# A change to a kernel

A Trainium2 kernel in raw Bass. Each change is traced through the code before it is run; then its result is given, and at the end why.

## The inputs

From the reference program:

~~~python
D_MODEL = 1024
BATCH = 1
SEQ = 256
DEPTH = 2
N_EVEN = (DEPTH + 1) // 2
N_ODD = DEPTH // 2
A_QK_DIM = 64
A_V_DIM = 2 * A_QK_DIM
A_WIDTH = D_MODEL // 2
A_HEADS = A_WIDTH // A_V_DIM
ROPE_DIM = A_QK_DIM // 4
ROPE_THETA = 500000.0
Q_BLOCK = 128
B_WIDTH = D_MODEL // 2
B_HEADS = 8
B_HEAD_DIM = B_WIDTH // B_HEADS
CONV_WIDTH = 4
LRU_C = 8.0
IN_WIDTH = 3 * A_WIDTH + 2 * B_WIDTH
POOL_WINDOWS = (2, 4, 8, 16)
POOL_GROUPS = len(POOL_WINDOWS)
POOL_GROUP_DIM = D_MODEL // POOL_GROUPS
FFN_DIM = 2816
N_EXPERTS = 8
TOP_K = 2
EXPERT_DIM = 3584
NORM_EPS = 1e-6
SUBLN_EPS = 1e-5
DEPTH_2 = 1
GRID_W = 64
CTX_LEN = 256
CHUNK = 64
F_TINY = 1e-30
DN_HEADS = 4
DN_DK = 128
DN_DV = 128
DN_QK = DN_HEADS * DN_DK
DN_V = DN_HEADS * DN_DV
CONV_K = 3
HG_HEADS = 4
HG_DK = 128
HG_DV = 128
HG_K = HG_HEADS * HG_DK
HG_V = HG_HEADS * HG_DV
N_GROUPS = 4
EXPERTS_PER_GROUP = 8
N_EXPERTS_2 = N_GROUPS * EXPERTS_PER_GROUP
TOP_K_IN_GROUP = 2
D_EXPERT = D_MODEL // 2
MOE_BLOCK = 128
def setup_inputs(seed=0):
    out = dict(first_inputs(seed))
    for name, value in second_inputs(seed + 1).items():
        if name != "x":
            out[name + "_2"] = value
    return out
def setup_inputs(seed=0):
    import zlib
    import numpy as np
    out = dict(_drawn_inputs(seed))
    spreads = {}
    factors = {'rg_ba': 8.0,
     'rg_bx': 8.0,
     'ctx_2': 4.888,
     'c_ctx_2': 8.0,
     'b_ada_2': 3.017,
     'g_mix_2': 8.0,
     'g_ffn_2': 5.401,
     'g_final_2': 7.408,
     'dn_norm_g_2': 8.0,
     'hg_norm_g_2': 8.0,
     'b_router_grp_2': 8.0,
     'b_router_exp_2': 35.772}
    for name, (base, spread) in spreads.items():
        noise = np.random.default_rng([zlib.crc32(name.encode()), seed]).standard_normal(out[name].shape)
        drawn = base * np.exp(spread * noise) if base else spread * noise
        out[name] = jnp.asarray(drawn.astype(out[name].dtype))
    for name, factor in factors.items():
        out[name] = (out[name] * factor).astype(out[name].dtype)
    return out
~~~

## The kernel

This version passes the check below. Parts that the changes do not touch are left out, as marked.

~~~python
import math
from contextlib import ExitStack
import numpy as np
import concourse.bass as bass
from concourse import mybir
F32 = mybir.dt.float32
ALU = mybir.AluOpType
ACT = mybir.ActivationFunctionType
AX = mybir.AxisListType
P = 128
D = 1024
KC = D // P
S = 256
NT = S // P
H = 4
EPS = 1e-6
# ... lines 17 to 20 left out
UW = 512
# ... lines 22 to 27 left out
C_ID, C_ONE, C_LE, C_GE, C_IOTA = 0, 128, 256, 384, 512
# ... lines 29 to 37 left out
    at, out = 0, {}
# ... lines 39 to 42 left out
OFF_A, NA = row_offsets(ROWS_A)
OFF_B, NB = row_offsets(ROWS_B)
# ... lines 45 to 52 stand in the diff
        ("Sg_sum", 1), ("attX_sum", 1), ("og_sum", 1), ("f_proj", 1), ("hz_proj", 1), ("gate_proj", 1),
        ("kdT_ready", 1), ("Sg_sum", 1), ("attX_sum", 1), ("og_sum", 1), ("o_ss", 1), ("gate_proj", 3), ("br", 8),
        ("grow_sum", 1), ("y2_ready", 2), ("grow_sum", 1), ("logits_ready", 1), ("rank2_sum", 1)],
    "ve_mixer1": [("eps_ready", 1), ("cols_ready", 1), ("lam_dot", 1), ("nl_ready", 1), ("qk_copied", 4),
# ... lines 57 to 63 stand in the diff
        ("qF_ready", 1)],
    "ve_hgrn2": [("y_gated", 1), ("lb_shift", 1), ("kk_ready", 1), ("f_parts", 1), ("gg_ready", 1), ("kd_ready", 1),
        ("hv_ready", 1), ("qe_ready", 1), ("Sg_ready", 1), ("attX_ready", 1), ("og_ready", 1), ("kk_ready", 1),
# ... lines 67 to 73 stand in the diff
        ("kTok_ready", 1), ("q_sq", 1), ("q_rs", 1)],
# ... lines 75 to 79 left out
def constants():
# ... lines 81 to 104 left out
    band = np.zeros((S, 4, S), np.float32)
# ... lines 106 to 110 left out
def build(nc, ins, out):
    ctx = ExitStack()
    with ctx:
# ... lines 114 to 128 left out
        def inc(name):
            if name not in shared:
                return sem(name)
            k = emitted[name] = emitted.get(name, 0) + 1
            group, value = place[name, k]
            emitted[group] = emitted.get(group, 0) + 1
            assert emitted[group] == value, (name, k)
            return sem(group)
        def at(name, value):
            if name not in shared:
                return sem(name), value
            group, total = place[name, value]
            return sem(group), total
        def sb(name, shape):
            return ctx.enter_context(nc.sbuf_tensor(name, shape, F32))
        ring = sb("ring", [P, NSLOT, SLOT])
        res = sb("res", [P, NT, D])
# ... lines 146 to 155 left out
        ps = ctx.enter_context(nc.psum_tensor("ps", [P, 8, 512], F32))
# ... lines 157 to 180 left out
        def bank(b, *dims):
            v = ps[:, b, :]
            if len(dims) == 2:
                v = ps[:, b, 0:dims[0] * dims[1]].rearrange("p (a b) -> p a b", a=dims[0])
            return v
        ident = table[:, C_ID:C_ID + P]
# ... lines 187 to 193 left out
        def colA(name, i=0, n=1):
            o = OFF_A[name][0] + i
            return pA[:, o:o + n]
# ... lines 197 to 199 left out
        def over(ap, n):
            shape = list(ap.shape)
            return ap[..., None].to_broadcast(shape + [n])
        def rep(ap, m):
            return ap[:, None, :].to_broadcast([P, m, ap.shape[-1]])
        xn = area(0, NT, D)
# ... lines 206 to 229 left out
        hTx = hT[:, :, 0:S]
# ... lines 231 to 233 left out
        poolT = area(5120, KC, S)
# ... lines 235 to 249 left out
        facc = area(7168, NT, D)
        ss, ms, lnv, rstd = sm(NT), sm(NT), sm(NT), sm(NT)
        lamv = area(16924, 4, 64)
        lams = sm(8)
# ... lines 254 to 267 left out
        mod = sm(48, 2)
        scT = [v[:, :].rearrange("p (k c) -> p k c", c=32) for v in (rowsA, rowsB)]
        gA, gC, gM = sm(KC), sm(KC), sm(KC)
# ... lines 271 to 277 left out
        hTc = hT[:, :, S:2 * S]
        cres = facc
        fgrow = area(15360, D)
# ... lines 281 to 324 left out
        frow = area(16384, D)
        dg2 = area(17408, KC, P)
        glrow = area(10240, D)
# ... lines 328 to 341 left out
        plan = [("win%d" % i, *cols("w_in_even", 512 * i), done)
                for i, done in enumerate((("qk_proj", 2), ("qk_proj", 4), ("v_proj", 1), ("xb_proj", 1), ("gb_proj", 1)))]
        plan += [("ada%d" % i, *cols("w_ada_2", 512 * i), ("ada", i // 4 + 1)) for i in range(12)]
        plan += [("wout%d" % i, *cols("w_out_even", 512 * i), ("y_ready", i + 1)) for i in range(2)]
        FU = [(u * UW, min(UW, FFN - u * UW)) for u in range(-(-FFN // UW))]
        for u, (f0, n) in enumerate(FU):
            seen = (f0 + n) // P
            plan += [("fg%d" % u, *cols("ffn_wg", f0, n), ("gu_ready", seen)),
# ... lines 350 to 356 stand in the diff
        U1 = F1 // UW
        UNITS = E1 * U1
        number = {e[0]: i for i, e in enumerate(plan)}
        COL = {"k": 512, "v": 1024, "q": 0, "zd": 1536, "hq": 2064, "f0": 2576, "hi": 3600, "f1": 3088, "hz": 4112,
               "gd0": 4624, "gd1": 5136, "gh0": 5648, "gh1": 6160}
        READ = {"k": ("S_ready", 8), "v": ("S_ready", 8), "q": ("S_ready", 8), "zd": ("zd_proj", 1), "hq": ("hq_proj", 1),
                "hi": ("hi_proj", 1), "f0": ("f_proj", 1), "f1": ("f_proj", 2), "hz": ("hz_proj", 1),
                "gd0": ("gate_proj", 1), "gd1": ("gate_proj", 2), "gh0": ("gate_proj", 3), "gh1": ("gate_proj", 4)}
# ... lines 365 to 394 left out
        def _(sp):
            def load(i, before):
                _, src, k, n, _ = entry(i)
# ... lines 398 to 403 left out
            def stream_units(x, R, first):
                def fetch(t, e, w, j):
                    s_ = 3 * (w % 2) + t
                    name, k = (("moe_wg", KC), ("moe_wu", KC), ("moe_wd", 4))[t]
                    src = ins[name][0][e, :, j * UW:(j + 1) * UW] if t < 2 else ins[name][0][e, j * UW:(j + 1) * UW, :]
# ... lines 409 to 448 left out
            def stream_pairs(x, R, first):
                def load_pair(p, need):
                    for part, w in enumerate([ins[n][0] for n in ("w_exp_gate_2", "w_exp_up_2", "w_exp_down_2")]):
                        if part == 0 and need is not None:
                            sp.wait_ge(*at("m2_g", need))
                        if part == 1 and need is not None:
                            sp.wait_ge(*at("m2_u", need))
                        if part == 2 and need is not None:
                            sp.wait_ge(*at("m2_dn", need))
                        for j in range(2):
                            s_ = 3 * j + part
                            if first[s_] and need is None:
                                sp.wait_ge(*at(first[s_][0], first[s_][1]))
                            dst = ring[:, s_, :].rearrange("p (k n) -> p k n", k=KC if part < 2 else 4)
# ... lines 463 to 468 left out
            def overflow_pairs():
                sp.wait_ge(*at("rounds2_ready", 1))
                rounds = sp.value_load(rounds_i[1][0:1, 0:1], min_val=1, max_val=8)
                with sp.If(rounds > 1):
                    sp.wait_ge(*at("m2_dn", PAIRS))
                    with sp.Fori(1, rounds) as r:
                        stream_pairs("x", r * PAIRS, [None] * NSLOT)
                        sp.wait_ge(*at("m2_dn", r * PAIRS + PAIRS))
                        sp.sem_inc(sem("rounds_streamed"), 1)
            before = [None] * NSLOT
            for i in range(len(plan)):
                if i == 1:
                    sp.wait_ge(*at("rows_in", 16 * (len(ROWS_A) + len(ROWS_B))))
                    sp.wait_ge(*at("x_in", 16))
                    sp.wait_ge(*at("table_in", 16))
                load(i, before[i % NSLOT])
                before[i % NSLOT] = plan[i][4]
# ... lines 486 to 488 left out
            for i in range(P2, M2):
                load(i, before[i % NSLOT])
# ... lines 491 to 499 stand in the diff
            def take(name):
                i = number[name]
                _, src, k, n, _ = entry(i)
# ... lines 503 to 522 left out
            def ada_cols(g):
# ... lines 524 to 526 left out
                for m in range(4):
                    last = nc.tensor.transpose(ps[:, (7, 4, 7)[g], m * P:(m + 1) * P], modrow[:, g % 2, m * P:(m + 1) * P], ident)
# ... lines 529 to 534 stand in the diff
                                                   xn[:, t, c * P:(c + 1) * P], ident)
                    if c % 2:
                        last.then_inc(inc("xnT_ready"), 1)
# ... lines 538 to 544 left out
            def units_round(x, R):
# ... lines 546 to 570 left out
                def expert(e, b, n0, h0):
                    x_ = xgT[:, b, 0:KC * C1].rearrange("p (k c) -> p k c", k=KC)
# ... lines 573 to 619 left out
            def pairs_round(x, R):
# ... lines 621 to 645 left out
                def pair(p, b):
                    x_ = xgT[:, b, :].rearrange("p (k c) -> p k c", k=KC)
# ... lines 648 to 690 left out
            def routed_units():
# ... lines 692 to 695 left out
                chain(ps[:, 7, 2 * E:3 * E], [(ones, seli[:, 0, 0:E]), (ones, seli[:, 1, 0:E])]).then_inc(inc("rank1_sum"), 1)
# ... lines 697 to 704 left out
            norm_T(0)
            pe.wait_ge(*at("rows_in", 16 * (len(ROWS_A) + len(ROWS_B))))
# ... lines 707 to 712 stand in the diff
                for m in range(4):
                    last = chain(ps[:, b + m // 2, (m % 2) * S:(m % 2 + 1) * S],
                                 [(w[:, k, m * P:(m + 1) * P], hTx[:, k, :]) for k in range(KC)])
# ... lines 716 to 737 left out
            for qt in range(NT):
# ... lines 739 to 758 left out
                last.then_inc(inc("wT_ready"), 1)
# ... lines 760 to 763 left out
                last.then_inc(inc("o_ready"), 1)
# ... lines 765 to 770 left out
                last.then_inc(inc("oT_ready"), 1)
# ... lines 772 to 778 left out
            last.then_inc(inc("gates_ready"), 1)
            ada_cols(2)
            pe.wait_ge(*at("mod_part", 3))
            for part in range(2):
                if part:
                    pe.wait_ge(*at("rec_ready", 1))
                for n in range(2):
# ... lines 786 to 790 left out
                    if part:
# ... lines 792 to 797 stand in the diff
                    u, j = chunks[n]
                    if j == 0:
                        g_, u_ = take("fg%d" % u), take("fu%d" % u)
                    last = mlp_up(g_, u_, j, n, S, hTx)
                if n >= 1:
# ... lines 803 to 805 left out
                    for t in range(NT):
                        for c in range(2):
                            last = mm(ps[:, 4 + 2 * t + c, :], actb[:, (n - 1) % 4, t * P:(t + 1) * P],
# ... lines 809 to 830 stand in the diff
            last.then_inc(inc("logits_ready"), 1)
            routed_units()
            w = take("k")
            pe.wait_ge(*at("res_ready", 4))
            for m in range(4):
# ... lines 836 to 841 stand in the diff
            w = take("v")
# ... lines 843 to 941 left out
            def value(s_, d):
# ... lines 943 to 1099 left out
            pe.wait_ge(*at("dg_ready", 1))
# ... lines 1101 to 1105 left out
            for n in range(2):
                w = take("wo%d" % n)
                for t in range(NT):
                    last = chain(ps[:, 4 + 2 * n + t, :], [(mg[:, k, t * P:(t + 1) * P], w[:, k, :]) for k in range(KC)])
                last.then_inc(inc("y2_ready"), 1)
            pe.wait_ge(*at("grow_ready", 1))
            pe.wait_ge(*at("dg_ready", 2))
            norm_T(5, 7)
            for i in range(2):
# ... lines 1115 to 1120 stand in the diff
            last.then_inc(inc("logits_ready"), 1)
            routed_pairs()
        @block.vector
        def _(ve):
            V = nc.vector
            def done(ins_, name="ve_step"):
                count[name] = count.get(name, 0) + 1
                ins_.then_inc(inc(name), 1)
                ve.wait_ge(*at(name, count[name]))
            def norm(i, src=res):
# ... lines 1131 to 1148 stand in the diff
                nT[0] += 1
                done(last, name)
            def top(E, lg_, m, oh):
                done(V.tensor_reduce(m, lg_, AX.X, ALU.max))
                done(V.tensor_tensor(oh, lg_, over(m, E), ALU.is_equal))
# ... lines 1154 to 1320 left out
            for qt in range(NT):
# ... lines 1322 to 1341 left out
                ve.wait_ge(*at("o_ready", qt + 1))
# ... lines 1343 to 1349 left out
                ve.wait_ge(*at("oT_ready", qt + 1))
# ... lines 1351 to 1359 left out
            done(V.tensor_tensor(gt, gt, gbF, ALU.mult), "gelu_in")
            ve.wait_ge(*at("rg_sig", 1))
            done(V.tensor_tensor(rg_r, rg_r, over(nl3, S), ALU.mult), "log_a")
# ... lines 1363 to 1366 left out
            done(V.tensor_scalar(rg_u, rg_u, -1.0, 0.0, ALU.mult, ALU.max), "one_minus")
# ... lines 1368 to 1374 left out
            done(V.scalar_tensor_tensor(mixT[:, 4:8, :], rg_h, 0.5, gel, ALU.mult, ALU.mult), "rec_ready")
            for n in range(2):
                ve.wait_ge(*at("y_ready", n + 1))
# ... lines 1378 to 1383 stand in the diff
            NFC = FFN // P
# ... lines 1385 to 1390 left out
            for t in range(NT):
# ... lines 1392 to 1414 stand in the diff
            norm_modulate(hTc, gC, mod[:, 0:8, 1], "hTc_ready")
            norm(4)
            norm_copy(2, colA("ln_ffn_odd", 0, 8))
            ve.wait_ge(*at("logits_ready", 1))
            done(V.tensor_copy(lgt[:, :, 0:E1], ps[:, 6, 0:NT * E1].rearrange("p (t e) -> p t e", t=NT)))
            route(1, E1, C1, lgt[:, :, 0:E1], None)
            gain = colA("ln_ffn_odd", 0, 8)
            def copy1(x_):
                C = C1
                for b in range(2):
                    last = V.tensor_tensor(x_[:, 4 * b:4 * b + 4, :], bank(5 + b, 4, C), over(gain[:, 4 * b:4 * b + 4], C), ALU.mult)
# ... lines 1426 to 1436 stand in the diff
            done(V.memset(xraw[:, :, :, S + 1:S + 2], 0.0))
            def conv(dst, c0, n):
                for m in range(4):
                    last = V.tensor_scalar(dst(m), xraw[:, m, 0:n, 0:S], colB("dn_conv_2", c0 + m), None, ALU.mult)
# ... lines 1441 to 1526 left out
            def value(s_, d):
# ... lines 1528 to 1649 left out
            for c in range(4):
                ve.wait_ge(*at("br", c + 1))
                gate = gd0[:, 2 * c:2 * c + 2, :] if c < 2 else sgt[:, 2 * c:2 * c + 2, :]
                done(V.tensor_tensor(mg[:, 2 * c:2 * c + 2, :], bank(4 + c, 2, S), gate, ALU.mult), "br_read")
            for c in range(4):
# ... lines 1655 to 1660 stand in the diff
                for t in range(NT):
                    done(V.tensor_tensor(sgt[:, 2 * (2 * n + t):2 * (2 * n + t) + 2, :], bank(4 + 2 * n + t, 2, S),
# ... lines 1663 to 1672 stand in the diff
            done(V.tensor_tensor(lg36, ps[:, 6, 0:NT * 36].rearrange("p (t e) -> p t e", t=NT), rep(brt, NT), ALU.add))
# ... lines 1674 to 1676 left out
            done(V.tensor_tensor(gdf, grp, over(gmx, 4), ALU.subtract), "grp_shift")
# ... lines 1678 to 1687 left out
            def copy2(x_):
                C = P
                for b in range(2):
                    for k in range(4):
                        c = 4 * b + k
                        last = V.tensor_scalar(x_[:, c, :], ps[:, 2 + b, k * C:(k + 1) * C], gM[:, c:c + 1],
# ... lines 1694 to 1706 stand in the diff
                return nc.scalar.activation(*a, **k)
            def done(ins_, name="ac_step"):
# ... lines 1709 to 1723 stand in the diff
                ac.wait_ge(*at("rounds%d_ready" % i, 1))
            def units_round(x, R):
                G_ = E1 + 1
                def turned(g, b):
# ... lines 1728 to 1730 left out
                    act(un_GcT[:, b, 4:6, :], ps[:, 5:7, 4 * C1:512], ACT.Copy).then_inc(inc("m1_gcT"), 1)
                gate = flat[:, 0:3 * S].rearrange("p (r m n) -> p r m n", r=3, m=2)[:, :, 0, :]
                turned(0, 0)
                with ac.Fori(0, E1 // 2) as p:
                    for b in range(2):
# ... lines 1736 to 1745 left out
                        act(ysb[:, 0:3 * S], flat[:, 3 * 512:3 * 512 + 3 * S], ACT.Copy).then_inc(inc("m1_y"), 1)
# ... lines 1747 to 1752 left out
            def pairs_round(x, R):
                G_ = PAIRS + 1
                def turned(g, b):
                    ac.wait_ge(*at("m2_gath", R * G_ + g + 1))
                    act(GcT[:, b, :, :], ps[:, 7, 0:NT * P].rearrange("p (t q) -> p t q", t=NT), ACT.Copy).then_inc(inc("m2_gcT"), 1)
                turned(0, 0)
                with ac.Fori(0, PAIRS // 2) as q:
                    for b in range(2):
# ... lines 1761 to 1765 left out
                        act(pr_actT, ps[:, 0, :].rearrange("p (c q) -> p c q", c=4), ACT.Copy).then_inc(inc("m2_aT"), 1)
                        turned(p + 1, 1 - b)
                        ac.wait_ge(*at("m2_dn", n))
                        act(ysb.rearrange("p (c n) -> p c n", c=2), ps[:, 4:6, :], ACT.Copy).then_inc(inc("m2_y"), 1)
# ... lines 1770 to 1775 left out
            ac.dma_start(rowsA[OFF_A["ln_mix_even"][0]:8, :], ins["ln_mix_even"][0].rearrange("(r d) -> r d", d=P)).then_inc(inc("rows_in"), 16)
# ... lines 1777 to 1782 left out
            for name, n in ROWS_B:
                o = OFF_B[name][0]
                v = ins[name] if name == "c_ctx_2" else ins[name][0]
# ... lines 1786 to 1793 stand in the diff
            done(act(nl2, nl, ACT.Exp, scale=-1.0))
            done(act(nl2, nl2, ACT.Ln, bias=1.0), "nl_ln")
# ... lines 1796 to 1799 left out
            done(last, "c_silu")
# ... lines 1801 to 1806 stand in the diff
                    if i >= 2:
                        ac.wait_ge(*at("ada_cols", i - 1))
                    act(modrow[:, i % 2, :], ps[:, 5 + i % 2, :], ACT.Copy).then_inc(inc("mod_row"), 1)
            ac.wait_ge(*at("hT_ready", 1))
            for qt in range(NT):
                nk = P * (qt + 1)
                ac.wait_ge(*at("s_shifted", qt + 1))
                done(act(sc[:, :, 0:nk], sc[:, :, 0:nk], ACT.Exp, scale=0.125), "s_exp")
                mod_rows(qt, qt + 1)
                ac.wait_ge(*at("o_ms", qt + 1))
                done(act(o4c, o4b, ACT.Ln))
# ... lines 1818 to 1823 stand in the diff
            for m in range(4):
# ... lines 1825 to 1850 stand in the diff
            ac.wait_ge(*at("vc_conv", 1))
            done(act(vc, vc, ACT.Silu), "vc_ready")
            ac.wait_ge(*at("qc_conv", 1))
            done(act(qc, qc, ACT.Silu))
# ... lines 1855 to 1860 stand in the diff
            done(act(spa, spa, ACT.Ln, bias=1.0), "sp_ln")
            ac.wait_ge(*at("k_ss", 1))
            done(act(sq, ps[:, 0:4, :], ACT.Ln, bias=epsc))
            done(act(sq, sq, ACT.Exp, scale=-0.5), "k_rs")
# ... lines 1865 to 1885 left out
            def turned(s_, d):
                ac.wait_ge(*at("At_ready", 2 * s_ + d + 1))
                act(WK[s_ % 2][d][1], banks(s_, d)[1], ACT.Copy).then_inc(inc("At_copied"), 1)
            def product(s_, d, l):
                g = s_ % 2
                ac.wait_ge(*at("P%d_ready" % g, level_count(s_, d, l)))
                act(WK[g][d][6], banks(s_, d)[0], ACT.Copy).then_inc(inc("P%d_copied" % g), 1)
            def key(s_, d):
                ac.wait_ge(*at("wT_dn", 2 * s_ + d + 1))
                act(WK[s_ % 2][d][2], banks(s_, d)[0], ACT.Copy, scale=-1.0).then_inc(inc("nw_ready"), 1)
# ... lines 1896 to 1907 left out
            ac.wait_ge(*at("S_ready", 8))
# ... lines 1909 to 1914 stand in the diff
            ac.wait_ge(*at("lb_shift", 1))
# ... lines 1916 to 1921 left out
            for d in range(2):
# ... lines 1923 to 1925 left out
                for h in range(H):
                    for dst, sign in ((ff, 1.0), (kk, -1.0)):
# ... lines 1928 to 1933 stand in the diff
                ac.wait_ge(*at("gg_ready", d + 1))
                end = 2 * S - 1 if d == 0 else S
                for h in range(H):
                    last = act(Wd[:, h, :], ggc[:, h, :], ACT.Exp, scale=-1.0, bias=ggc[:, h, end - S:end - S + 1])
                done(last, "kd_exp")
                done(act(eg, ggx, ACT.Exp), "eg_exp")
                if d == 1:
                    ac.wait_ge(*at("hz_proj", 1))
                    for h in range(H):
                        last = act(zh[:, h, :].rearrange("p (c r) -> p c r", r=4), permuted(ps[:, 4 + h // 2, (h % 2) * S:(h % 2 + 1) * S]), ACT.Silu)
# ... lines 1944 to 1949 stand in the diff
                    ac.wait_ge(*at("Wd_ready", 8 * d + l + 1))
                    w_ = W2[l % 2].rearrange("p h (n s b) -> p (h n) s b", s=2, b=1 << l)
                    act(w_[:, :, 1 - d, :], w_[:, :, 1 - d, :], ACT.Exp)
                    act(w_[:, :, d, :], w_[:, :, d, :], ACT.Exp, scale=-1.0).then_inc(inc("W_exp"), 1)
            ac.wait_ge(*at("og_ready", 2))
            done(act(rs, og, ACT.Square), "o_sq")
# ... lines 1956 to 1961 stand in the diff
                done(act(sgt[:, 4 * i:4 * i + 4, :], ps[:, 2 * (i % 2):2 * (i % 2) + 2, :].rearrange("p b (h q) -> p (b h) q", h=2),
# ... lines 1963 to 1977 stand in the diff
            po.dma_start(res[:, :, :], ins["x"][0].rearrange("(t p) d -> p t d", p=P)).then_inc(inc("x_in"), 16)
            po.dma_start(table[:, :], ins["k_table"]).then_inc(inc("table_in"), 16)
            po.dma_start(const1, ins["k_table1"]).then_inc(inc("table1_in"), 16)
# ... lines 1981 to 1986 stand in the diff
                for h in range(8):
                    o = 64 * (h % 2)
                    po.dma_start(wgate[o:o + 64, g, h // 2, o:o + 64], ins[name][0, h]).then_inc(inc("wgate_in"), 16)
            po.wait_ge(*at("act_ready", 1))
            po.dma_start(cres, ins["ctx_2"][0].rearrange("(t p) d -> p t d", p=P)).then_inc(inc("ctx_in"), 16)
            po.dma_start(rw1, ins["router_w"][0].rearrange("(k p) e -> p k e", p=P)).then_inc(inc("router1_in"), 16)
            po.dma_start(brow, ins["pool_scale"].to_broadcast([P, D])).then_inc(inc("pool_scale_in"), 16)
            po.dma_start(fgrow, ins["final_g"][None, :].to_broadcast([P, D])).then_inc(inc("fgrow_in"), 16)
            po.dma_start(wba[:, :, :], ins["w_in_2"][0, :, 2048:2064].rearrange("(k p) n -> p k n", p=P)).then_inc(inc("wba_in"), 16)
            po.dma_start(alog, ins["dn_a_log_2"][0].rearrange("a b -> (a b)")[None, :].to_broadcast([P, 8])).then_inc(inc("dt_in"), 16)
            po.dma_start(dtb, ins["dn_dt_bias_2"][0].rearrange("a b -> (a b)")[None, :].to_broadcast([P, 8])).then_inc(inc("dt_in"), 16)
            po.wait_ge(*at("bg_ready", 1))
            po.wait_ge(*at("vTok_ready", 1))
            po.wait_ge(*at("kTok_ready", 1))
            po.wait_ge(*at("qF_ready", 1))
            def offs(s_, d, l):
                g = s_ % 2
                if l <= 2:
                    po.wait_ge(*at("At_copied", 2 * s_ + d + 1))
                else:
                    po.wait_ge(*at("P%d_ready" % g, level_count(s_, d, l - 2)))
                G.tensor_tensor(WK[g][d][2 + l % 2], WK[g][d][1], rep(level_mask(l, d == 0), 4), ALU.mult)\
                    .then_inc(inc("Aoff%d_ready" % g), 1)
            def key_decayed(s_, d):
                g, t = s_ % 2, TILE[d][s_]
                po.wait_ge(*at("T%d_ready" % g, t_count(s_, d, 0)))
                G.tensor_tensor(WK[g][d][0], kTok[:, t, :, :], over(bg[:, t, 4 * d:4 * d + 4], P), ALU.mult)
            def key_to_end(s_, d):
                g, t = s_ % 2, TILE[d][s_]
                po.wait_ge(*at("Aoff%d_ready" % g, level_count(s_, d, 6)))
                po.wait_ge(*at("eR", 2 * s_ + d + 1))
# ... lines 2018 to 2020 left out
            def value_scaled(s_, d):
                g, t = s_ % 2, TILE[d][s_]
                po.wait_ge(*at("P%d_ready" % g, level_count(s_, d, 5)))
# ... lines 2024 to 2045 left out
            for d in range(2):
                for l in range(8):
# ... lines 2048 to 2054 left out
                    g_ = ggx.rearrange("p h (n c) -> p (h n) c", c=2 * b)
# ... lines 2056 to 2072 left out
def kernel(**inputs):
# ... lines 2074 to 2076 left out
    arrays, ins = {}, {}
    given = {name: inputs[name] for name in NAMES}
    given.update(constants())
    for name, a in given.items():
        a = np.ascontiguousarray(a)
        arrays["in_" + name] = a
        ins[name] = nc.dram_tensor("in_" + name, a.shape, mybir.dt.from_np(a.dtype), kind="ExternalInput").ap()
# ... lines 2084 to 2087 left out
~~~

## The check

Each version is built for the chip and then run in the instruction-level simulator with its race detector on. The run must end, and the outputs must be finite and agree with the reference within bounds. A version can fail by a data race, a semaphore race, a deadlock, NaN or inf, wrong values, a read of memory that it has not written, or a refusal by the build. The simulator fills memory that was never written with NaN and refuses most reads of bytes that still belong to an earlier tile.

## Change 1, to the kernel above

~~~diff
--- before.py
+++ after.py
@@ -45,8 +45,8 @@
 SHARED = {
     "pe_mixer1": [("colsT_ready", 1), ("qk_proj", 4), ("v_proj", 1), ("xb_proj", 1), ("gb_proj", 1),
         ("rot_ready", 1), ("scores_ready", 1), ("wT_ready", 1), ("o_ready", 1), ("oT_ready", 1), ("scores_ready", 1),
-        ("wT_ready", 1), ("o_ready", 1), ("oT_ready", 1), ("gates_ready", 1), ("y_ready", 2), ("pool_ready", 1),
-        ("pool_y", 1), ("logits_ready", 1), ("rank1_sum", 1)],
+        ("wT_ready", 1), ("o_ready", 1), ("oT_ready", 1), ("gates_ready", 1), ("y_ready", 2), ("pool_ready", 4),
+        ("pool_y", 4), ("logits_ready", 1), ("rank1_sum", 1)],
     "pe_deltanet": [("k_proj", 4), ("v2_proj", 4), ("q_proj", 1), ("ba_proj", 1), ("k_ss", 1), ("gcs_sum", 1),
         ("kT_ready", 1), ("vT_ready", 1), ("q_ss", 1)],
     "pe_hgrn2": [("zd_proj", 1), ("o_ss", 1), ("hq_proj", 1), ("f_proj", 1), ("hi_proj", 1), ("kdT_ready", 1),
@@ -57,7 +57,7 @@
         ("v_copied", 1), ("xb_copied", 1), ("xc_ready", 1), ("rope_done", 1), ("s_shifted", 1), ("w_ready", 1),
         ("wT_copied", 1), ("o_copied", 1), ("o_ms", 1), ("o_normed", 1), ("o_copied", 1), ("s_shifted", 1),
         ("w_ready", 1), ("wT_copied", 1), ("o_copied", 1), ("o_ms", 1), ("o_normed", 1), ("o_copied", 1),
-        ("gelu_in", 1), ("log_a", 1), ("one_minus", 1), ("rec_ready", 1), ("poolT_copied", 1),
+        ("gelu_in", 1), ("log_a", 1), ("one_minus", 1), ("rec_ready", 1), ("poolT_copied", 4),
         ("hTc_ready", 1), ("sel1_ready", 1), ("top1_diff", 1), ("rounds1_ready", 1)],
     "ve_deltanet": [("kraw", 1), ("kc_conv", 1), ("vraw", 1), ("vc_conv", 1), ("qraw", 1), ("qc_conv", 1),
         ("g_pre", 1), ("gdec_ready", 1), ("gcs_ready", 1), ("bg_ready", 1), ("kF_ready", 1), ("vTok_ready", 1),
@@ -67,7 +67,7 @@
         ("f_parts", 1), ("gg_ready", 1), ("kd_ready", 1), ("qe_ready", 1), ("Sg_ready", 1), ("attX_ready", 1),
         ("og_ready", 1), ("y_gated", 1), ("dg_ready", 1), ("br_read", 4), ("mg_ready", 1), ("dg_ready", 1),
         ("grp_shift", 1), ("sel2_ready", 1), ("top2_diff", 1), ("rounds2_ready", 1)],
-    "ve_end": [("result", 1)],
+    "ve_end": [("result", 2)],
     "ac_mixer1": [("lam_exp", 1), ("nl_ln", 1), ("c_silu", 1), ("gb_copied", 1), ("s_exp", 1), ("o_rstd", 1),
         ("s_exp", 1), ("o_rstd", 1), ("gelu_tanh", 1), ("rg_sig", 1), ("rg_exp", 1), ("rg_sqrt", 1), ("top1_exp", 1)],
     "ac_deltanet": [("k_sq", 1), ("vc_ready", 1), ("ba_read", 1), ("sp_ln", 1), ("k_rs", 1), ("egc_ready", 1),
@@ -350,7 +350,7 @@
                      ("fu%d" % u, *cols("ffn_wu", f0, n), ("gu_ready", seen)),
                      ("fd%d" % u, *rows("ffn_wd", f0, n // P), ("down_done", seen))]
         plan += [("band", ins["k_band"].rearrange("(k p) g t -> p k (g t)", p=P), NT, 4 * S, ("pool_ready", 1))]
-        plan += [("poolw", ins["pool_w"][0].rearrange("g (k p) n -> p (g k) n", p=P), 8, S, ("pool_y", 1))]
+        plan += [("poolw", ins["pool_w"][0].rearrange("g (k p) n -> p (g k) n", p=P), 8, S, ("pool_y", 4))]
         while len(plan) % NSLOT:
             plan.append(("pad%d" % len(plan), None, 0, 0, ("down_done", 1)))
         M1 = len(plan)
@@ -491,9 +491,10 @@
                 before[i % NSLOT] = entry(i)[4]
             stream_pairs("m", 0, before)
             overflow_pairs()
-            sp.wait_ge(*at("result", 1))
-            sp.dma_start(out[0].rearrange("(t p) d -> p t d", p=P), res[:, :, :]).then_inc(inc("out_stored"), 16)
-            sp.wait_ge(*at("out_stored", 16))
+            for t in range(NT):
+                sp.wait_ge(*at("result", t + 1))
+                sp.dma_start(out[0, t * P:(t + 1) * P, :], res[:, t, :]).then_inc(inc("out_stored"), 16)
+            sp.wait_ge(*at("out_stored", 16 * NT))
         @block.tensor
         def _(pe):
             mm = nc.tensor.matmul
@@ -529,6 +530,7 @@
                 last.then_inc(inc("ada_cols"), 1)
             def norm_T(i, x_at=None):
                 pe.wait_ge(*at("xn_ready", (i if x_at is None else x_at) + 1))
+                pe.wait_ge(*at("xn_act", (i if x_at is None else x_at) + 1))
                 for c in range(KC):
                     for t in range(NT):
                         last = nc.tensor.transpose(ps[:, c // 2, (c % 2) * S + t * P:(c % 2) * S + (t + 1) * P],
@@ -707,6 +709,7 @@
             nc.tensor.transpose(ps[:, 7, 0:NA], rowsA[0:NA, :], ident[0:NA, 0:NA])
             nc.tensor.transpose(ps[:, 7, 128:128 + NB], rowsB[0:NB, :], ident[0:NB, 0:NB]).then_inc(inc("colsT_ready"), 1)
             pe.wait_ge(*at("hT_ready", 1))
+            pe.wait_ge(*at("hT_act", 1))
             pe.wait_ge(*at("cols_ready", 1))
             for b, name in ((4, "win0"), (0, "win1")):
                 w = take(name)
@@ -792,6 +795,7 @@
                         last.then_inc(inc("y_ready"), 1)
             norm_T(1)
             pe.wait_ge(*at("hT_ready", 2))
+            pe.wait_ge(*at("hT_act", 2))
             chunks = [(u, j) for u, (f0, n) in enumerate(FU) for j in range(n // P)]
             for n in range(len(chunks) + 1):
                 if n < len(chunks):
@@ -809,22 +813,26 @@
                                       d_[:, j, c * 512:(c + 1) * 512], start=(n == 1), stop=(n == len(chunks)))
                     last.then_inc(inc("down_done"), 1)
             pe.wait_ge(*at("xn_ready", 3))
+            pe.wait_ge(*at("xn_act", 3))
             w = take("band")
             for c in range(KC):
                 last = chain(ps[:, c // 2, (c % 2) * S:(c % 2 + 1) * S],
                              [(xn[:, t, c * P:(c + 1) * P], w[:, t, (c // 2) * S:(c // 2 + 1) * S]) for t in range(NT)])
-            last.then_inc(inc("pool_ready"), 1)
-            pe.wait_ge(*at("poolT_copied", 1))
+                if c % 2:
+                    last.then_inc(inc("pool_ready"), 1)
             w = take("poolw")
-            for t in range(NT):
-                for g in range(4):
+            for g in range(4):
+                pe.wait_ge(*at("poolT_copied", g + 1))
+                for t in range(NT):
                     last = chain(ps[:, 4 + 2 * t + g // 2, (g % 2) * S:(g % 2 + 1) * S],
                                  [(poolT[:, 2 * g + k, t * P:(t + 1) * P], w[:, 2 * g + k, :]) for k in range(2)])
-            last.then_inc(inc("pool_y"), 1)
+                last.then_inc(inc("pool_y"), 1)
             norm_T(2, 3)
             pe.wait_ge(*at("hTc_ready", 1))
+            pe.wait_ge(*at("hTc_act", 1))
             norm_T(3, 4)
             pe.wait_ge(*at("hT_ready", 3))
+            pe.wait_ge(*at("hT_act", 3))
             pe.wait_ge(*at("router1_in", 16))
             for t in range(NT):
                 last = chain(ps[:, 6, t * E1:(t + 1) * E1], [(hTx[:, k, t * P:(t + 1) * P], rw1[:, k, :]) for k in range(KC)])
@@ -836,6 +844,7 @@
                 chain(ps[:, 4 + m, S:2 * S], [(w[:, k, m * P:(m + 1) * P], hT[:, k, S:2 * S]) for k in range(KC)])
             norm_T(4, 6)
             pe.wait_ge(*at("hT_ready", 4))
+            pe.wait_ge(*at("hT_act", 4))
             for m in range(4):
                 chain(ps[:, 4 + m, 0:S], [(w[:, k, m * P:(m + 1) * P], hTx[:, k, :]) for k in range(KC)])\
                     .then_inc(inc("k_proj"), 1)
@@ -1115,6 +1124,7 @@
                 last = mm(ps[:, 4 + i, :], ones, dg2[:, 4 * i:4 * i + 4, :], start=True, stop=True)
             last.then_inc(inc("grow_sum"), 1)
             pe.wait_ge(*at("hT_ready", 5))
+            pe.wait_ge(*at("hT_act", 5))
             pe.wait_ge(*at("router2_in", 64))
             for t in range(NT):
                 last = chain(ps[:, 6, t * 36:(t + 1) * 36], [(hTx[:, k, t * P:(t + 1) * P], wre[:, k, :]) for k in range(KC)])
@@ -1131,18 +1141,22 @@
                 ve.wait_ge(*at("sumsq", i + 1))
                 done(V.tensor_scalar(ms, ss, 1.0 / D, EPS, ALU.mult, ALU.add), "ms_ready")
                 ve.wait_ge(*at("rstd_ready", i + 1))
+                done(V.tensor_scalar(xn[:, 0, :], src[:, 0, :], rstd[:, 0:1], None, ALU.mult), "xn_ready")
+            def norm_result(i, row, names):
+                ve.wait_ge(*at("sumsq", i + 1))
+                done(V.tensor_scalar(ms, ss, 1.0 / D, EPS, ALU.mult, ALU.add), "ms_ready")
+                ve.wait_ge(*at("rstd_ready", i + 1))
                 for t in range(NT):
-                    last = V.tensor_scalar(xn[:, t, :], src[:, t, :], rstd[:, t:t + 1], None, ALU.mult)
-                done(last, "xn_ready")
+                    done(V.scalar_tensor_tensor(res[:, t, :], res[:, t, :], rstd[:, t:t + 1], row, ALU.mult, ALU.mult), names[t])
             def norm_copy(i, gain):
-                for b in range(4):
+                for b in (0, 2):
                     ve.wait_ge(*at("xnT_ready", 4 * nT[0] + b + 1))
                     last = V.tensor_tensor(hTx[:, 2 * b:2 * b + 2, :], bank(b, 2, S), over(gain[:, 2 * b:2 * b + 2], S), ALU.mult)
                 nT[0] += 1
                 done(last, "hT_ready")
             nT = [0]
             def norm_modulate(dst, gain, shift, name):
-                for c in range(KC):
+                for c in (0, 1, 4, 5):
                     ve.wait_ge(*at("xnT_ready", 4 * nT[0] + c // 2 + 1))
                     last = V.tensor_scalar(dst[:, c, :], ps[:, c // 2, (c % 2) * S:(c % 2 + 1) * S], gain[:, c:c + 1],
                                            shift[:, c:c + 1], ALU.mult, ALU.add)
@@ -1378,6 +1392,8 @@
                 for t in range(NT):
                     last = V.tensor_tensor(res[:, t, n * 512:(n + 1) * 512], res[:, t, n * 512:(n + 1) * 512],
                                            ps[:, 4 + 2 * n + t, :], ALU.add)
+                    if n and t == 0:
+                        last.then_inc(inc("res_half"), 1)
             done(last, "res_ready")
             norm(1)
             norm_copy(1, colA("ln_ffn_even", 0, 8))
@@ -1392,23 +1408,25 @@
                 for c in range(2):
                     last = V.tensor_tensor(res[:, t, c * 512:(c + 1) * 512], res[:, t, c * 512:(c + 1) * 512],
                                            ps[:, 4 + 2 * t + c, :], ALU.add)
+                if t == 0:
+                    last.then_inc(inc("res_half"), 1)
             done(last, "res_ready")
             norm(2)
-            ve.wait_ge(*at("pool_ready", 1))
             for b in range(4):
-                last = V.tensor_tensor(poolT[:, 2 * b:2 * b + 2, :], bank(b, 2, S),
-                                       over(colA("ln_mix_odd", 2 * b, 2), S), ALU.mult)
-            done(last, "poolT_copied")
+                ve.wait_ge(*at("pool_ready", b + 1))
+                V.tensor_tensor(poolT[:, 2 * b:2 * b + 2, :], bank(b, 2, S),
+                                over(colA("ln_mix_odd", 2 * b, 2), S), ALU.mult).then_inc(inc("poolT_copied"), 1)
             ve.wait_ge(*at("pool_scale_in", 16))
-            ve.wait_ge(*at("pool_y", 1))
-            for t in range(NT):
-                for c in range(2):
+            for c in range(2):
+                ve.wait_ge(*at("pool_y", 2 * c + 2))
+                for t in range(NT):
                     last = V.tensor_tensor(ps[:, 4 + 2 * t + c, :], ps[:, 4 + 2 * t + c, :], brow[:, c * 512:(c + 1) * 512], ALU.mult)
-            done(last)
-            for t in range(NT):
-                for c in range(2):
+                done(last)
+                for t in range(NT):
                     last = V.tensor_tensor(res[:, t, c * 512:(c + 1) * 512], res[:, t, c * 512:(c + 1) * 512],
                                            ps[:, 4 + 2 * t + c, :], ALU.add)
+                    if c and t == 0:
+                        last.then_inc(inc("res_half"), 1)
             done(last, "res_ready")
             ve.wait_ge(*at("ctx_in", 16))
             norm(3, cres)
@@ -1426,11 +1444,8 @@
                 return last
             routed_units(copy1)
             done(V.memset(lams[:, 7:8], 0.0), "res_ready")
-            norm(5)
             ve.wait_ge(*at("fgrow_in", 16))
-            for t in range(NT):
-                last = V.tensor_tensor(res[:, t, :], xn[:, t, :], fgrow, ALU.mult)
-            done(last, "res_ready")
+            norm_result(5, fgrow, ("res_half", "res_ready"))
             norm(6)
             norm_modulate(hTx, gA, mod[:, 0:8, 0], "hT_ready")
             V.memset(xraw[:, :, :, 0:1], 0.0)
@@ -1655,6 +1670,9 @@
                 ve.wait_ge(*at("br", 4 + c + 1))
                 done(V.tensor_tensor(mtmp, bank(4 + c, 2, S), sgt[:, 8 + 2 * c:10 + 2 * c, :], ALU.mult))
                 done(V.tensor_tensor(mg[:, 2 * c:2 * c + 2, :], mg[:, 2 * c:2 * c + 2, :], mtmp, ALU.add), "mg_ready" if c == 3 else "ve_step")
+            for c in range(8):
+                last = V.tensor_scalar(dg2[:, c, :], ident, mod[:, 40 + c, 0:1], None, ALU.mult)
+            done(last, "dg_ready")
             ve.wait_ge(*at("grow_ready", 1))
             for n in range(2):
                 ve.wait_ge(*at("y2_ready", n + 1))
@@ -1663,10 +1681,9 @@
                                          grow[:, n * 512:(n + 1) * 512].rearrange("p (a b) -> p a b", a=2), ALU.mult))
                     last = V.tensor_tensor(res[:, t, n * 512:(n + 1) * 512], res[:, t, n * 512:(n + 1) * 512],
                                            sgt[:, 2 * (2 * n + t):2 * (2 * n + t) + 2, :].rearrange("p a b -> p (a b)"), ALU.add)
-            for c in range(8):
-                last2 = V.tensor_scalar(dg2[:, c, :], ident, mod[:, 40 + c, 0:1], None, ALU.mult)
-            done(last2, "dg_ready")
-            done(V.memset(lams[:, 7:8], 0.0), "res_ready")
+                    if n and t == 0:
+                        last.then_inc(inc("res_half"), 1)
+            done(last, "res_ready")
             norm(7)
             norm_modulate(hTx, gM, mod[:, 24:32, 0], "hT_ready")
             ve.wait_ge(*at("logits_ready", 2))
@@ -1694,13 +1711,11 @@
                                                mod[:, 24 + c, 0:1], ALU.mult, ALU.add)
                 return last
             routed_pairs(copy2)
-            done(V.tensor_tensor(facc, facc, frow[:, None, :].to_broadcast([P, NT, D]), ALU.mult))
-            done(V.tensor_tensor(res[:, :, :], res[:, :, :], facc, ALU.add), "res_ready")
-            norm(8)
+            for t in range(NT):
+                done(V.tensor_tensor(facc[:, t, :], facc[:, t, :], frow, ALU.mult))
+                done(V.tensor_tensor(res[:, t, :], res[:, t, :], facc[:, t, :], ALU.add), ("res_half", "res_ready")[t])
             ve.wait_ge(*at("glrow_in", 16))
-            for t in range(NT):
-                last = V.tensor_tensor(res[:, t, :], xn[:, t, :], glrow, ALU.mult)
-            done(last, "result")
+            norm_result(8, glrow, ("result", "result"))
         @block.scalar
         def _(ac):
             def act(*a, **k):
@@ -1709,15 +1724,31 @@
                 count[name] = count.get(name, 0) + 1
                 ins_.then_inc(inc(name), 1)
                 ac.wait_ge(*at(name, count[name]))
-            def norm(i, src=res, need=None):
-                name, value = need or ("res_ready", i)
-                ac.wait_ge(*at(name, value))
+            def functions(names):
+                nc.scalar.preload_act_table_set(names)
+            LN_EXP, SIG_TANH = "natural_log_exp_and_others", "sigmoid_and_others"
+            def norm(i, src, needs, scaled=True):
                 for t in range(NT):
+                    ac.wait_ge(*at(*needs[t]))
                     last = act(xn[:, t, :], src[:, t, :], ACT.Square, accum_out=ss[:, t:t + 1])
                 done(last, "sumsq")
                 ac.wait_ge(*at("ms_ready", i + 1))
                 done(act(lnv, ms, ACT.Ln))
                 done(act(rstd, lnv, ACT.Exp, scale=-0.5), "rstd_ready")
+                if scaled:
+                    act(xn[:, 1, :], src[:, 1, :], ACT.Copy, scale=rstd[:, 1:2]).then_inc(inc("xn_act"), 1)
+            nT = [0]
+            def gained(dst, gain, name, shift=None):
+                for b in (1, 3):
+                    ac.wait_ge(*at("xnT_ready", 4 * nT[0] + b + 1))
+                    for c in (2 * b, 2 * b + 1):
+                        x_, g_ = ps[:, b, (c % 2) * S:(c % 2 + 1) * S], gain[:, c:c + 1]
+                        if shift is None:
+                            last = act(dst[:, c, :], x_, ACT.Copy, scale=g_)
+                        else:
+                            last = act(dst[:, c, :], x_, ACT.Identity, scale=g_, bias=shift[:, c:c + 1])
+                nT[0] += 1
+                last.then_inc(inc(name), 1)
             def route(i):
                 ac.wait_ge(*at("top%d_diff" % i, 1))
                 done(act(e2_, dm, ACT.Exp), "top%d_exp" % i)
@@ -1786,8 +1817,10 @@
                 if len(v.shape) == 2:
                     v = v.rearrange("a b -> (a b)")
                 ac.dma_start(rowsB[o:o + n, :], v.rearrange("(r d) -> r d", d=P)).then_inc(inc("rows_in"), 16)
-            norm(0, res, ("x_in", 16))
+            functions(LN_EXP)
+            norm(0, res, [("x_in", 16)] * 2)
             ac.wait_ge(*at("cols_ready", 1))
+            gained(hTx, colA("ln_mix_even", 0, 8), "hT_act")
             ac.wait_ge(*at("lam_dot", 1))
             done(act(lams[:, 2:4], lams[:, 0:2], ACT.Exp), "lam_exp")
             done(act(nl, colA("rg_lam", 0, 4), ACT.Abs))
@@ -1801,6 +1834,7 @@
             ac.wait_ge(*at("gb_proj", 1))
             act(gbF[:, 0:2, :], bank(4, 2, S), ACT.Copy)
             done(act(gbF[:, 2:4, :], bank(5, 2, S), ACT.Copy), "gb_copied")
+            functions(LN_EXP)
             def mod_rows(i0, i1):
                 for i in range(i0, i1):
                     ac.wait_ge(*at("ada", i + 1))
@@ -1818,6 +1852,7 @@
                 done(act(o4c, o4c, ACT.Exp, scale=-0.5), "o_rstd")
                 if qt:
                     mod_rows(2, 3)
+            functions(SIG_TANH)
             ac.wait_ge(*at("gelu_in", 1))
             done(act(gel, gt, ACT.Tanh, scale=0.7978845608028654), "gelu_tanh")
             ac.wait_ge(*at("gates_ready", 1))
@@ -1825,26 +1860,38 @@
                 act(rg_r[:, m, :], ps[:, m // 2, (m % 2) * S:(m % 2 + 1) * S], ACT.Sigmoid, bias=colA("rg_ba", m))
                 last = act(rg_i[:, m, :], ps[:, 2 + m // 2, (m % 2) * S:(m % 2 + 1) * S], ACT.Sigmoid, bias=colA("rg_bx", m))
             done(last, "rg_sig")
+            functions("exp_and_others")
             ac.wait_ge(*at("log_a", 1))
             done(act(rg_a, rg_r, ACT.Exp))
             done(act(rg_r, rg_r, ACT.Tanh), "rg_exp")
+            functions("sqrt_and_others")
             ac.wait_ge(*at("one_minus", 1))
             done(act(rg_u, rg_u, ACT.Sqrt), "rg_sqrt")
-            norm(1)
+            functions(LN_EXP)
+            norm(1, res, [("res_half", 1), ("res_ready", 1)])
+            gained(hTx, colA("ln_ffn_even", 0, 8), "hT_act")
+            functions("silu_and_others")
             for n in range(FFN // P):
                 ac.wait_ge(*at("gu_ready", n + 1))
                 if n >= 4:
                     ac.wait_ge(*at("act_ready", n - 3))
                 act(sgb[:, n % 4, :], ps[:, n % 4, 0:256], ACT.Silu).then_inc(inc("sg_ready"), 1)
-            norm(2)
+            functions(LN_EXP)
+            norm(2, res, [("res_half", 2), ("res_ready", 2)])
             ac.wait_ge(*at("ctx_in", 16))
-            norm(3, cres, ("poolT_copied", 1))
+            norm(3, cres, [("poolT_copied", 4)] * 2)
+            gained(hTc, gC, "hTc_act", mod[:, 0:8, 1])
             ac.wait_ge(*at("hTc_ready", 1))
-            norm(4, res, ("res_ready", 3))
+            norm(4, res, [("res_half", 3), ("res_ready", 3)])
+            gained(hTx, colA("ln_ffn_odd", 0, 8), "hT_act")
             route(1)
+            functions("silu_and_others")
             routed_units()
-            norm(5, res, ("res_ready", 4))
-            norm(6, res, ("res_ready", 5))
+            functions(LN_EXP)
+            norm(5, res, [("res_ready", 4)] * 2, False)
+            norm(6, res, [("res_half", 4), ("res_ready", 5)])
+            gained(hTx, gA, "hT_act", mod[:, 0:8, 0])
+            functions("silu_and_others")
             ac.wait_ge(*at("kc_conv", 1))
             done(act(kc, kc, ACT.Silu))
             done(act(sq, kc, ACT.Square), "k_sq")
@@ -1855,6 +1902,7 @@
             ba = ps[:, 6, 0:64].rearrange("p (t n) -> p t n", t=4)
             ac.wait_ge(*at("g_pre", 1))
             done(act(beta, ba[:, :, 0:8], ACT.Sigmoid), "ba_read")
+            functions(LN_EXP)
             done(act(alog, alog, ACT.Exp))
             done(act(spa, gdec, ACT.Abs))
             done(act(spa, spa, ACT.Exp, scale=-1.0))
@@ -1909,6 +1957,7 @@
             done(act(rs, oF, ACT.Square), "o_sq")
             ac.wait_ge(*at("zd_proj", 1))
             done(act(zs, ps[:, 0:2, :].rearrange("p b (h q) -> p (b h) q", h=2), ACT.Silu), "z_silu")
+            functions(LN_EXP)
             ac.wait_ge(*at("o_ss", 1))
             done(act(rs, ps[:, 2:4, :].rearrange("p b (h q) -> p (b h) q", h=2), ACT.Ln, scale=1.0 / P, bias=epsc))
             done(act(rs, rs, ACT.Exp, scale=-0.5), "rs_done")
@@ -1928,6 +1977,7 @@
                         act(dst[:, h, 0:S].rearrange("p (c r) -> p c r", r=4), permuted(ps[:, 4 + h, 0:S]), ACT.Sigmoid, scale=sign)
                         last = act(dst[:, h, S:2 * S], ps[:, 4 + h, S:2 * S], ACT.Sigmoid, scale=sign)
                 done(last, "f_sig")
+                functions(LN_EXP)
                 ac.wait_ge(*at("f_parts", d + 1))
                 act(f2, f2, ACT.Ln)
                 done(act(ff, ff, ACT.Ln), "f_ln")
@@ -1944,6 +1994,7 @@
                     done(last, "z_silu")
                     ac.wait_ge(*at("gate_proj", 1))
                     done(act(gd0, ps[:, 6:8, :].rearrange("p b (h q) -> p (b h) q", h=2), ACT.Sigmoid), "gate_sig")
+                    functions(LN_EXP)
                 ac.wait_ge(*at("kdT_ready", d + 1))
                 done(act(kdTok, ps[:, 0:2, :].rearrange("p t (h q) -> p t h q", h=H), ACT.Copy), "kdTok_ready")
                 for l in range(8):
@@ -1956,6 +2007,7 @@
             ac.wait_ge(*at("o_ss", 2))
             done(act(rs, ps[:, 6:8, :].rearrange("p b (h q) -> p (b h) q", h=2), ACT.Ln, scale=1.0 / P, bias=epsc))
             done(act(rs, rs, ACT.Exp, scale=-0.5), "rs_done")
+            functions(SIG_TANH)
             ac.wait_ge(*at("y_gated", 2))
             for i in range(1, 4):
                 ac.wait_ge(*at("gate_proj", i + 1))
@@ -1963,15 +2015,19 @@
                          ACT.Sigmoid), "gate_sig")
             ac.wait_ge(*at("grow_sum", 1))
             done(act(grow.rearrange("p (a b) -> p a b", a=2), ps[:, 0:2, :], ACT.Copy), "grow_ready")
-            norm(7, res, ("res_ready", 6))
+            functions(LN_EXP)
+            norm(7, res, [("res_half", 5), ("res_ready", 6)])
+            gained(hTx, gM, "hT_act", mod[:, 24:32, 0])
             ac.wait_ge(*at("grow_sum", 2))
             done(act(frow.rearrange("p (a b) -> p a b", a=2), ps[:, 4:6, :], ACT.Copy), "frow_ready")
             gdf = oh2[:, :, 0:4]
             ac.wait_ge(*at("grp_shift", 1))
             done(act(gdf, gdf, ACT.Exp), "grp_exp")
             route(2)
+            functions("silu_and_others")
             routed_pairs()
-            norm(8, res, ("res_ready", 7))
+            functions(LN_EXP)
+            norm(8, res, [("res_half", 6), ("res_ready", 7)], False)
         @block.gpsimd
         def _(po):
             G = nc.gpsimd
@@ -1981,6 +2037,7 @@
             for i, name in enumerate(("lam_q1", "lam_q2", "lam_k1", "lam_k2")):
                 po.dma_start(lamv[:, i, :], ins[name].to_broadcast([P, 64])).then_inc(inc("lam_in"), 16)
             po.wait_ge(*at("hT_ready", 1))
+            po.wait_ge(*at("hT_act", 1))
             G.memset(wgate, 0.0).then_inc(inc("wgate_zero"), 1)
             po.wait_ge(*at("wgate_zero", 1))
             for g, name in enumerate(("rg_wa", "rg_wx")):
~~~

### Trace

1. The hunks in order.
- SHARED: `pool_ready`, `pool_y`, `poolT_copied` go from 1 to 4 increments, `result` from 1 to 2.
- `poolw` plan entry: release becomes `("pool_y", 4)`. The `band` entry above it is context.
- Output: one store per half, on `result` 1 and 2.
- PE: new waits on `xn_act`, `hT_act`, `hTc_act`; pool products signalled per pair of chunks (banks 0-3) and per group (banks 4-7).
- ACT: table preloads; `norm` takes a need per half and writes `xn[:, 1, :]`; `gained` handles banks 1 and 3.
- Pool: one more wait, `hT_act` 1.

2. SHARED order. `inc` asserts that increments appear in list order. PE emits four `pool_ready` (c = 1, 3, 5, 7), then four `pool_y`; VE emits `rec_ready`, four `poolT_copied`, `hTc_ready`. The moved `dg_ready` still falls between `mg_ready` and `grp_shift`. `result` is emitted twice. The assertions hold.

3. Split of xn. ACT ends `rstd_ready` with `done`, which waits for its own increment, so its scaled copy reads a finished `rstd`. VE waits `rstd_ready` before half 0. PE's `norm_T` waits both `xn_ready` and `xn_act`, so both halves are covered when the counts are right; step 8 counts them.

4. Split of hT. VE reads banks 0 and 2, ACT banks 1 and 3, so the two readers share no bank, as the Trainium skill's PSUM page requires. VE now waits only for `xnT_ready` 4*nT+3; may norm 4's Square then overwrite xn while PE still transposes norm 3's last chunks? ACT is the writer, and its own `gained` waited 4*nT+4 first. Closed by that wait. PE waits `hTc_ready` and `hTc_act` before `norm_T(3, 4)` rewrites banks 0-3.

5. Half-ready residual. In the y section the increment sits at n = 1, t = 0, after VE's n = 0 write of the same row; the FFN places it after c = 1 of t = 0, the pool at c = 1, t = 0. VE is strict FIFO per the Trainium skill's PSUM page, so both column halves of row block 0 are covered. A weakness: in `norm_result`, `done(..., "res_half")` starts its private count at 1 although three raw increments came before, so its own wait is already met. The next operation touches only t = 1, and its `res_ready` wait has the right count (5). ACT waits `res_half` 4. No harm follows.

6. Pool pipeline. Trip b = 0: VE waits `pool_ready` 1, which PE raises after c = 1, so bank 0 is complete while PE writes bank 1. Group g = 0: PE waits `poolT_copied` 1 and reads poolT chunks 0 and 1, those written by b = 0. The last group waits 4 and reads chunks 6 and 7. VE's c = 0 waits `pool_y` 2 and uses banks 4 and 6; PE then writes 5 and 7. The c = 1 trip waits 4. Banks and poolT close.

7. Release of the weight slots. The plan line reads `("band", ..., NT, 4 * S, ("pool_ready", 1))`. Is 1 still the end of PE's use of band? PE takes `w = take("band")` and reads `w[:, t, (c // 2) * S:...]` for c = 0 to 7:
- c = 0, 1 read columns 0-255, then `pool_ready` 1;
- c = 2, 3 read 256-511, then 2;
- c = 4, 5 read 512-767, then 3;
- c = 6, 7 read 768-1023, then 4.
Release 1 now comes after two of the eight chains. `at("pool_ready", 1)` returns the group total of the first increment, not of the fourth. The neighbour `poolw` was moved to 4; band was not.
Who refills the slot? Plan indices: 5 win, 12 ada, 2 wout (0-18), six FFN units of three entries (19-36), band 37, poolw 38. The streams use slots `3 * (w % 2) + t`, that is 0-5; with six slots band sits in 37 mod 6 = 1, poolw in 2, and pads fill 39-41. Slot 1 then receives the first `moe_wu` tile (w = 0, t = 1). Slot 0 before it last held `fd5`, released by `down_done` 22, which precedes band's chains. So nothing printed holds the queue back beyond `before[1] = ("pool_ready", 1)`. The NSLOT line and the body of `stream_units` are left out; the printed counterpart `stream_pairs` waits exactly `first[s_]` before its first load, and `before` is kept for that use.
The DMA into slot 1 is therefore ordered only after c = 1, while PE still reads that slot for c = 2 to 7: twelve matmuls with 256 columns remain. No semaphore orders those reads before the write. This is a read against a DMA write of the same SBUF bytes: a data race.

8. Count of `xn_ready`. PE's `norm_T(4, 6)` and `norm_T(5, 7)` are unchanged, waiting for 7 and 8. VE's `norm` runs for 0, 1, 2, 3, 4, 6, 7; norm 5 is now `norm_result`, whose names are `res_half` and `res_ready`. After norm 6 the count is therefore 6. `xn_act` also stands at 6, because ACT calls norm 5 with `scaled` False. The earlier waits (`norm_T(3, 4)` for 5) fit. At `norm_T(4, 6)` PE waits for 7; VE waits in `norm_modulate` for `xnT_ready` 17, of which only 16 have come; ACT waits for more in `gained`. None can move: a hang, certain, but after the whole first MoE.

9. Moved dg2. The new write stands before `ve.wait_ge(*at("grow_ready", 1))`. Whether the first `grow_sum` reads dg2 or another buffer is in lines left out (1101-1105), so no finding rests on it. It is in any case past the hang of step 8.

10. Remaining places. Each output half waits its own `result` count and the last wait is 32, with both stores counted in full. In `norm_result`, writing res in place follows `sumsq`, hence ACT's read. ACT's `Copy` with a `[P, 1]` scale fits the Trainium skill's account of per-partition scale operands. Whether `preload_act_table_set` takes these set names is for the builder; the Trainium skill lists most of the names but not the call.

11. Weighing. Two faults are met. The band slot is released after a quarter of its reads, during the pool products; the missing count for norm 5 stops the run later, after the first routed experts. The release fault comes first in time, and the race detector sees an SBUF write with nothing ordering it after PE's reads. The forecast is a data race on band's ring slot; if the left-out stream code happened to hold that load back, the hang at `norm_T(4, 6)` would remain.

Verdict before the run: it fails with a data race (chance of passing: 2 in 100).

### Result

The version failed with a data race.

~~~text
RaceCondition: Single-core race (core 0)
WRITE(ring) without proper synchronization with prior op READ(ring) which is PE instruction #829, but this WRITE is only synchronized with PE instructions through #826. The current op is SDMA packets on HWDGE queue of SP (qSPDynamicHW) engines 0,1,2,3,4,5,6,7,8,9,10,11,12,13,14,15 (#40 on engine 0).
Prior Instruction I-2136 :  PE Matmult out=[dt.float32@ps_set+768:[[4096, 128], [1, 256]]] in=[dt.float32@ring_set+4352:[[24576, 128], [1, 256]], dt.float32@arena_set+384:[[18700, 128], [1, 128]]] start_tensor_calc=True stop_tensor_calc=False tile_size=(128, 128) tile_position=(0, 0) 
Current Instruction I-136 :  SP DMACopy wait:S[pe_mixer1]>=21 out=[dt.float32@ring_set+4096:[[24576, 128], [512, 8], [1, 512]]] in=[dt.float32@in_moe_wu_set:[[3584, 128], [458752, 8], [1, 512]]] queue=qSPDynamicHW mode=Copy oob_is_err=True cce_op=AluOpType.bypass single_packet=False ant_dge_precooked=True  update:S[loaded1]+=16
~~~

## Trying a fix

Step 7 found it: `pe_mixer1` 21 is `pool_ready` 1, PE through #826, whereas #829 reads band at ring+4352 for c = 3. Band must release at `pool_ready` 4, total 24. Step 8's hang is mended too: `norm_T` needs positions 5 and 6.

~~~diff
--- before.py
+++ after.py
@@ -350,5 +350,5 @@
                      ("fu%d" % u, *cols("ffn_wu", f0, n), ("gu_ready", seen)),
                      ("fd%d" % u, *rows("ffn_wd", f0, n // P), ("down_done", seen))]
-        plan += [("band", ins["k_band"].rearrange("(k p) g t -> p k (g t)", p=P), NT, 4 * S, ("pool_ready", 1))]
+        plan += [("band", ins["k_band"].rearrange("(k p) g t -> p k (g t)", p=P), NT, 4 * S, ("pool_ready", 4))]
         plan += [("poolw", ins["pool_w"][0].rearrange("g (k p) n -> p (g k) n", p=P), 8, S, ("pool_y", 4))]
         while len(plan) % NSLOT:
@@ -843,5 +843,5 @@
             for m in range(4):
                 chain(ps[:, 4 + m, S:2 * S], [(w[:, k, m * P:(m + 1) * P], hT[:, k, S:2 * S]) for k in range(KC)])
-            norm_T(4, 6)
+            norm_T(4, 5)
             pe.wait_ge(*at("hT_ready", 4))
             pe.wait_ge(*at("hT_act", 4))
@@ -1120,5 +1120,5 @@
             pe.wait_ge(*at("grow_ready", 1))
             pe.wait_ge(*at("dg_ready", 2))
-            norm_T(5, 7)
+            norm_T(5, 6)
             for i in range(2):
                 last = mm(ps[:, 4 + i, :], ones, dg2[:, 4 * i:4 * i + 4, :], start=True, stop=True)
~~~

The fourth `pool_ready` follows all sixteen band matmuls, so the `moe_wu` load is ordered after them. The sixth and seventh increments of `xn_ready` and `xn_act` belong to norms 6 and 7, which the new positions name. The remaining risk is storage in left-out lines: VE now leaves `norm_modulate` before the last transposes, `dg2` is written earlier, and ACT writes `xn` at `res_half`. Any of these could meet an aliased tile. Chance of passing: 66 in 100.

The patched version passed the check.

The check found no race or hang in the patched version, which was not run on a chip. The patch cures the fault. It gives up the refill of slot 1 during the later band chains and keeps the split increments. The two `norm_T` hunks were not run apart from the `band` hunk. The forecast's aliasing risks rested on left-out storage lines, and the check reported none.

## Why change 1 failed

The deciding rule comes from the code: the load that refills a slot must be ordered after the last read of that slot. The release value in `plan` has to give that order unless another wait already gives it, and for band's slot no other wait did. Before the change, the single `pool_ready` followed all eight chains and protected the band slot.

The second rule concerns counts: the value that `norm_T` waits for must be the number of `xn_ready` and `xn_act` increments made up to that norm.

On a chip nothing else printed orders the refill after these reads either; the Trainium skill's architecture page makes engines synchronise only through semaphores, so a run could read expert weights as band weights. Whether timing hides it is not known.

The trace in hindsight. The trace reached the reported cause. Step 7 decided it, and it holds. That step leaned on the left-out body of `stream_units`; the printed wait of 21 settles that doubt.

Step 8's hang is a second fault by the count in the code. It was not run by itself, since the race stopped the failing version first and the patched version mends both. The pass of the patched version also shows that the build takes the table preloads and that the simulator accepts the moved `dg2` write, which steps 10 and 9 left open.

To carry over. When one completion increment is split into several, look up every waiter on the old count, including release values held in a prefetch table, and let each wait for an increment that covers all the work it depends on. For a load that refills a slot, that work is every read of the old contents. When a producer call is replaced, recount the increments that later fixed waits expect.
